# A change to a kernel

A Trainium2 kernel in raw Bass. Each change is traced through the code before it is run; then its result is given, and at the end why.

## The inputs

From the reference program:

~~~python
D_MODEL = 1024
BATCH = 1
SEQ = 512
DEPTH = 1
DEC_BATCH = 8
DEC_SEQ = 8
PAST_LEN = 1024
PAGE_SIZE = 128
HEAD_DIM = 64
MIX_WIDTH = D_MODEL
GROUP_WIDTH = MIX_WIDTH // 4
N_GROUP_HEADS = GROUP_WIDTH // HEAD_DIM
H_RWKV = N_GROUP_HEADS
H_FOX = N_GROUP_HEADS
H_MOBA = N_GROUP_HEADS
H_SB = N_GROUP_HEADS
H_ATT = H_FOX + H_MOBA + H_SB
RWKV_DECAY_RANK = 64
RWKV_A_RANK = 64
RWKV_GATE_RANK = 128
N_RWKV_COLS = 3 * GROUP_WIDTH + RWKV_DECAY_RANK + RWKV_A_RANK + RWKV_GATE_RANK
N_IN = N_RWKV_COLS + 3 * H_ATT * HEAD_DIM + H_FOX
D_FF = 4 * D_MODEL
MOBA_BLOCK = 256
MOBA_TOPK = 3
Q_BLOCK = 128
MOBA_Q_BLOCK = 64
RMS_EPS = 1e-6
RWKV_GN_EPS = 64e-5
RWKV_DECAY_OFFSET = 0.5
FORGET_BIAS = 3.0
POOL_NUM = 5
POOL_DEN = 4
kernel_name = 'hybrid_rwkv7_fox_moba_stickbreaking_step'
~~~

The reference program's inputs, by name, type and shape:

~~~text
x_prompt: float32 [1, 512, 1024]
x_sample: float32 [8, 8, 1024]
cache_kv: float32 [1, 80, 128, 2, 12, 64]
cache_logf: float32 [1, 80, 128, 4]
state_wkv: float32 [1, 8, 4, 64, 64]
state_shift: float32 [1, 8, 1024]
page_table: int32 [8, 8]
attn_norm: float32 [1, 1024]
w_in: float32 [1, 1024, 3332]
rwkv_mu: float32 [1, 1024]
rwkv_w0: float32 [1, 256]
rwkv_w_up: float32 [1, 64, 256]
rwkv_a0: float32 [1, 256]
rwkv_a_up: float32 [1, 64, 256]
rwkv_g_up: float32 [1, 128, 256]
rwkv_k_k: float32 [1, 256]
rwkv_k_a: float32 [1, 256]
rwkv_r_k: float32 [1, 4, 64]
rwkv_gn_w: float32 [1, 256]
rwkv_gn_b: float32 [1, 256]
q_norm: float32 [1, 8, 64]
k_norm: float32 [1, 8, 64]
b_forget: float32 [1, 4]
w_out: float32 [1, 1024, 1024]
mlp_norm: float32 [1, 1024]
w_mlp_up: float32 [1, 1024, 4096]
w_mlp_down: float32 [1, 4096, 1024]
~~~

## The kernel

This version passes the check below. Parts that the changes do not touch are left out, as marked.

~~~python
from contextlib import ExitStack
import numpy as np
import concourse.bass as bass
from concourse import mybir
F32 = mybir.dt.float32
I32 = mybir.dt.int32
F32R = mybir.dt.float32r
ALU = mybir.AluOpType
ACT = mybir.ActivationFunctionType
AX = mybir.AxisListType
D = 1024
SEQ, DB, DT = 512, 8, 8
NS = DB * DT
T = SEQ + NS
PAST, PAGE = 1024, 128
NPG = PAST // PAGE
HD = 64
H_ATT = 12
AW = H_ATT * HD
# ... lines 20 to 25 left out
NEG = -1e30
SP_MAX = 30.0
RMS_EPS = 1e-6
GN_EPS = 64e-5
DECAY = -float(np.exp(-0.5))
KEYS = PAST + NS
BLK = 256
NBLK = PAST // BLK
C_AN, C_MN, C_MU, C_W0, C_A0, C_KK, C_KA, C_RK, C_GW, C_GB, C_QN = 0, 8, 16, 24, 26, 28, 30, 32, 34, 36, 38
C_BM = 44
C_BF = 52
N_PRM = 56
K_ID, K_ONE, K_CAU, K_STR, K_ID64 = 0, 128, 256, 384, 512
# ... lines 39 to 46 stand in the diff
    p = np.arange(128)
    cst = np.zeros((128, N_CST), np.float32)
    cst[:, K_ID:K_ID + 128] = np.eye(128)
    cst[:, K_ONE:K_ONE + 128] = (p[:, None] // 64 == p[None, :] // 64)
    cst[:, K_CAU:K_CAU + 128] = np.where(p[None, :] <= p[:, None], 0, NEG)
    cst[:, K_STR:K_STR + 128] = np.where(p[None, :] < p[:, None], 0, NEG)
    q = p % 64
    t = np.arange(64)
    cst[:, K_ID64:K_ID64 + 64] = (q[:, None] == t[None, :])
    rc = np.zeros((128, N_RC), np.float32)
    same = q[:, None] // DT == t[None, :] // DT
    for at, keep in ((R_SU, q[:, None] < t[None, :]), (R_IU, q[:, None] <= t[None, :])):
        for c in range(NCH):
            rc[:, at + c * CH:at + (c + 1) * CH] = keep if c < NCH - 1 else keep & same
    def level(a, b, m):
        return (a // (2 * m) == b // (2 * m)) & (a // m % 2 == 1) & (b // m % 2 == 0)
    for n, m in enumerate((2, 4, 8, 16, 32)):
        rc[:, R_LEV + n * 64:R_LEV + (n + 1) * 64] = level(t[None, :], q[:, None], m)
    rc[:, R_L1:R_L1 + 64] = level(q[:, None], t[None, :], 1)
    rc[:, R_L1T:R_L1T + 64] = level(t[None, :], q[:, None], 1)
    for b in range(DB):
# ... lines 68 to 85 stand in the diff
def build(nc, d, o):
    ctx = ExitStack()
    with ctx:
        def sb(name, shape, dt=F32):
            return ctx.enter_context(nc.sbuf_tensor(name, shape, dt))
        def sem(name):
            return ctx.enter_context(nc.semaphore(name))
        cst = sb("cst", [128, N_CST])
        rc = sb("rc", [128, N_RC])
        prm = sb("prm", [128, N_PRM])
        NW = 3
        VQ = sb("VQ", [128, 7680])
# ... lines 98 to 100 left out
        with ExitStack() as before:
            W, HM, QK, AR = (before.enter_context(nc.sbuf_tensor(n, shape, F32)) for n, shape in (
# ... lines 103 to 114 left out
        PS = ctx.enter_context(nc.psum_tensor("PS", [128, 8 * 512], F32))
        ident = cst[:, K_ID:K_ID + 128]
        ones_head = cst[:, K_ONE:K_ONE + 128]
        hT = HM
        mixT = HM
        qT, kT = QK[:, 0:6, :], QK[:, 6:12, :]
        xin = VQ[:, 0:5 * D].rearrange("p (t c) -> p t c", t=5)
        V = VQ[:, 0:5 * AW].rearrange("p (t c) -> p t c", t=5)
# ... lines 123 to 131 left out
        ARf = AR[:, :, :].rearrange("p a c -> p (a c)")
# ... lines 133 to 151 left out
        nmax = small[:, 192:200]
        rsum = small[:, 200:208]
        rinv = small[:, 208:216]
        gate = small[:, 216:220]
        gsel = small[:, 220:224]
        gmin = small[:, 224:226]
        onec = small[:, 226:227]
        lfx = small[0:NS, 228:260]
        X4 = VQ[:, 5 * AW:]
        S0 = X4[:, 0:1024].rearrange("p (a b i) -> p a b i", a=2, b=DB)
# ... lines 162 to 174 stand in the diff
            nonlocal w0
            ap = Wf[:, w0:w0 + n]
            w0 += n
            return ap.rearrange(shape_str, **kw) if shape_str else ap
        cb = wpart(4 * SEQ, "p (h k) -> p h k", h=4)
        P4 = wpart(4 * 512, "p (r k) -> p r k", r=4)
        Pp = [P4[:, r, :] for r in range(4)] + [X4[:, 3136:3648]]
        PTp = wpart(2 * 512, "p (r k) -> p r k", r=2)
        Ya = wpart(2 * AW, "p (r k) -> p r k", r=2)
        T1p = wpart(2 * 512, "p (r k) -> p r k", r=2)
        T2p = wpart(520)
# ... lines 186 to 198 stand in the diff
        uf = X6[:, 2 * T:4 * T].rearrange("p (r t) -> p r t", r=2)
        in_const = sem("in_const")
        in_resid = sem("in_resid")
# ... lines 202 to 210 left out
        stored = sem("stored")
# ... lines 212 to 253 left out
        rw_done = sem("rw_done")
# ... lines 255 to 269 left out
        pv_ps = sem("pv_ps")
        pv_ev = sem("pv_ev")
        mt_ps = sem("mt_ps")
# ... lines 273 to 296 stand in the diff
        x2_std = sem("x2_std")
        x2s_ready = sem("x2s_ready")
        h2_ps = sem("h2_ps")
# ... lines 300 to 308 left out
        w_lo = sem("w_lo")
        y_ps = sem("y_ps")
        y_ready = sem("y_ready")
# ... lines 312 to 319 stand in the diff
        w_dn = d["w_mlp_down"][0].rearrange("(k p) c -> p k c", p=128)
        QC = 384
# ... lines 322 to 366 left out
        def page_at(eng, n):
            return bass.ds(eng.value_load(pt_sb[0:1, n:n + 1], min_val=0, max_val=d["cache_kv"].shape[1] - 1), 1)
# ... lines 369 to 377 left out
        UNITS = [(qt, h) for qt in range(4) for h in range(H_ATT)]
# ... lines 379 to 383 left out
        for n in range(len(STEPS)):
# ... lines 385 to 387 left out
            elif n >= R_AHEAD:
                done = (n - R_AHEAD + 1) * A_BESIDE // (len(STEPS) - R_AHEAD)
                ORDER += [("A", i) for i in range((n - R_AHEAD) * A_BESIDE // (len(STEPS) - R_AHEAD), done)]
# ... lines 391 to 396 stand in the diff
            for i, (t0, nr) in enumerate(TILES):
                sp.dma_start(xin[0:nr, i, :], xrows(i)).then_inc(in_x[i], 16)
            sp.dma_start(cst[:, :], d["cst"]).then_inc(in_const, 16)
            sp.dma_start(prm[:, :], d["prm"]).then_inc(in_const, 16)
            sp.dma_start(small[:, 128:192], d["shift0"]).then_inc(in_const, 16)
            sp.dma_start(pt_sb[:, :], d["page_table"].rearrange("(o b) n -> o (b n)", o=1)).then_inc(in_const, 16)
            sp.dma_start(rc[:, :], d["rc"]).then_inc(in_rc, 16)
            def load_w(n):
                if n >= NW:
                    sp.wait_ge(*used(n - NW))
                sp.dma_start(wview(n), pieces[n]).then_inc(in_w[n % NW], 16)
            def load_mlp(q):
                if q >= 2:
                    sp.wait_ge(w_hi, q - 1)
                    sp.wait_ge(w_lo, q - 1)
                sp.dma_start(mlp_view(Wraw, q), mlp[q]).then_inc(in_raw[q % 2], 16)
            for n in range(NW):
                load_w(n)
            sp.wait_ge(xT_ps, 5)
            sp.dma_start(lora[:, 0:256], d["lora_wa"]).then_inc(in_lora, 16)
            sp.dma_start(lora[:, 256:512], d["rwkv_g_up"][0]).then_inc(in_lora, 16)
            sp.dma_start(knorm, d["k_norm"].rearrange("l h d -> l (h d)").to_broadcast([128, 512])).then_inc(in_kn, 16)
            for n in range(NW, P_OUT):
                load_w(n)
            sp.wait_ge(qkv_ps, 30)
            sp.dma_start(Wf[:, w0 - N_PC:w0], d["pcst"]).then_inc(in_pc, 16)
            sp.wait_ge(tr_ps, 20)
            sp.wait_ge(k_out, 16 * 10)
            sp.dma_start(X4[:, 0:1024], d["s0"]).then_inc(in_s0, 16)
            sp.wait_ge(in_const, 16 * 4)
            for n in range(DB * NPG):
# ... lines 428 to 452 stand in the diff
            for q in range(2, NM):
                load_mlp(q)
            for i, (t0, nr) in enumerate(TILES):
                sp.wait_ge(y_ready, 16 + i)
                sp.dma_start(orows("y", i, 0, D), x2[0:nr, i, :]).then_inc(y_stored, 16)
            sp.wait_ge(y_stored, 16 * 5)
            sp.wait_ge(stored, 16 * (5 + 5 + 2))
            sp.wait_ge(k_out, 16 * 10)
            sp.wait_ge(shift_out, 16 * 2)
        @block.gpsimd
        def _(pool):
# ... lines 464 to 466 left out
            for g in (2, 3):
                pool.wait_ge(qk_normed, 5 * (g + 1))
                for i, (t0, nr) in enumerate(TILES):
                    c0 = (g - 2) * QC
                    pool.dma_start(orows("kv", i, c0, c0 + QC), ring[0:nr, g % 2, i, :]).then_inc(k_out, 16)
            pool.wait_ge(qkv_ev, 30)
            for i, (t0, nr) in enumerate(TILES):
                pool.dma_start(orows("kv", i, AW, 2 * AW), V[0:nr, i, :]).then_inc(stored, 16)
            pool.wait_ge(logf_ready, 1)
            for i, (t0, nr) in enumerate(TILES):
                pool.dma_start(orows("logf", i, 0, 4), logf[0:nr, 4 * i:4 * i + 4]).then_inc(stored, 16)
            pool.wait_ge(rw_done, 1)
# ... lines 479 to 489 stand in the diff
            pe.wait_ge(in_const, 16 * 4)
            for i, (t0, nr) in enumerate(TILES):
# ... lines 492 to 495 left out
                for k in range(KT):
                    last = turn(PS[:, base + k * 128:base + k * 128 + nr], xs[0:nr, i, k * 128:(k + 1) * 128],
                                ident[0:nr, 0:nr])
# ... lines 499 to 531 left out
            def head_sums(j0, slot_n):
                for a in range(2):
# ... lines 534 to 536 left out
                    src = slot(slot_n)[:, a, :]
# ... lines 538 to 549 left out
            for j in range(6):
                if j >= 2:
                    pe.wait_ge(lora_ev, j - 1)
                rows = (slice(0, 64), slice(64, 128), slice(0, 128))[j // 2]
# ... lines 554 to 589 left out
            def rwkv_products():
# ... lines 591 to 649 left out
                for a in range(2):
                    base = begin("Y", a, "U")
                    for c in range(NCH):
# ... lines 653 to 655 left out
                        if c == 8:
                            for h in (slice(0, 64), slice(64, 128)):
                                for b in range(DB):
                                    c0 = SEQ + b * DT
# ... lines 660 to 695 left out
            def scores(u):
                qt, h = UNITS[u]
                nk = (qt + 1) * 128
                if u >= 2:
                    pe.wait_ge(s_ev, u - 1)
                rows = slice(64 * (h % 2), 64 * (h % 2) + 64)
# ... lines 702 to 712 left out
            def times_v(u):
# ... lines 714 to 717 left out
                c0 = 7 * 512
# ... lines 719 to 722 left out
            def turn_y(qt):
                pe.wait_ge(pv_ev, min(12 * (qt + 1) + 1, NU))
                for n in range(2):
                    if 2 * qt + n:
                        pe.wait_ge(mt_ev, 2 * qt + n)
                    for j in range(3):
                        c0 = (3 * n + j) * 128
# ... lines 730 to 732 left out
            for what, i in ORDER:
                if what == "R":
                    next(rwkv)
                elif what == "L":
                    log_sums(i)
                elif what == "A":
# ... lines 739 to 744 left out
                        times_v(i - 7)
                    if i < NU:
# ... lines 747 to 831 stand in the diff
                for t, (t0, nr) in enumerate(TILES):
                    n = g * 5 + t
                    if n >= 8:
                        pe.wait_ge(o_ev, n - 7)
                    for k in range(KT):
                        last = mm(PS[0:nr, (n % 8) * 512:(n % 8 + 1) * 512], mixT[:, k, t0:t0 + nr],
# ... lines 838 to 900 left out
        def _(act):
            steps = [0]
            def link(ins):
                steps[0] += 1
                ins.then_inc(a_step, 1)
                act.wait_ge(a_step, steps[0])
# ... lines 907 to 916 left out
            def take(g):
                for t, (t0, nr) in enumerate(TILES):
# ... lines 919 to 921 left out
                    src = PS[0:nr, (n % 4) * 512:(n % 4) * 512 + QC]
# ... lines 923 to 944 left out
            for j in range(6):
                act.wait_ge(lora_ps, j + 1)
                dst = halves(slot((8, 9, 10)[j // 2])[:, j % 2, :])
# ... lines 948 to 969 left out
            def attend(i):
                u = i - 6
                if 0 <= u < NU:
                    nk = (UNITS[u][0] + 1) * 128
# ... lines 974 to 984 left out
                if 0 <= u < NU:
                    nk = (UNITS[u][0] + 1) * 128
                    bias = nmax[:, u % 8:u % 8 + 1]
                    x = Pp[u % NP_][:, 0:nk]
                    if is_sb(u):
                        n_sb[0] += 1
                        act.wait_ge(sb_in, n_sb[0])
                        f(x, x, ACT.Exp, bias=bias).then_inc(p_out, 1)
                    else:
                        act.wait_ge(a_in, u + 1)
                        f(x, x, ACT.Exp, bias=bias, accum_out=rsum[:, u % 8:u % 8 + 1]).then_inc(p_out, 1)
                u = i - 2
                if is_sb(u):
                    t1 = T1p[:, u % 2, 0:(UNITS[u][0] + 1) * 128]
                    act.wait_ge(a_in, u + 1)
                    link(f(t1, t1, ACT.Exp))
                    f(t1, t1, ACT.Ln, bias=1.0).then_inc(a_mid, 1)
            for what, i in ORDER:
                if what == "A":
                    attend(i)
                elif (what, i) == ("L", 2):
                    for h in range(4):
                        act.wait_ge(cb_ps, h + 1)
                        f(cb[:, h, :], PS[:, (4 + h) * 512:(5 + h) * 512], ACT.Copy).then_inc(cb_ready, 1)
                elif (what, i) == ("G", 0):
# ... lines 1010 to 1066 stand in the diff
                if q >= 2:
                    act.wait_ge(*mlp_used(q - 2))
                act.wait_ge(in_raw[q % 2], 16 * (q // 2 + 1))
                f(WH[:, q % 2, :], Wraw[:, q % 2, :], ACT.Copy).then_inc(w_hi, 1)
# ... lines 1071 to 1073 left out
            for i, (t0, nr) in enumerate(TILES):
                act.wait_ge(o_ev, 6 + i)
                f(xs[0:nr, i, :], x2[0:nr, i, :], ACT.Square, accum_out=ssq[0:nr, i:i + 1]).then_inc(x2_ssq, 1)
                act.wait_ge(x2_ssq, i + 1)
                f(rstd[:, i:i + 1], ssq[:, i:i + 1], ACT.Sqrt, scale=1.0 / D, bias=eps).then_inc(x2_std, 1)
            for i, (t0, nr) in enumerate(TILES):
                act.wait_ge(h2_f, i + 1)
                f(h2H[:, :, t0:t0 + nr], h2f[:, i % 2, :, 0:nr], ACT.Copy).then_inc(h2_hi, 1)
# ... lines 1082 to 1099 left out
        def _(dve):
            steps = [0]
            def link(ins):
                steps[0] += 1
                ins.then_inc(v_step, 1)
                dve.wait_ge(v_step, steps[0])
            tt, ts, stt = nc.vector.tensor_tensor, nc.vector.tensor_scalar, nc.vector.scalar_tensor_tensor
            copy, red, recip = nc.vector.tensor_copy, nc.vector.tensor_reduce, nc.vector.reciprocal
            MUL, ADD, SUB, MAX, MIN = ALU.mult, ALU.add, ALU.subtract, ALU.max, ALU.min
# ... lines 1109 to 1142 left out
            for m in range(8):
                ins = stt(xm[:, m, :], xm[:, m, :], col(C_MU + m), pT[:, m, :], MUL, ADD)
# ... lines 1145 to 1164 left out
            def norm_scale(g):
# ... lines 1166 to 1168 left out
                for t, (t0, nr) in enumerate(TILES):
                    x = ring[0:nr, g % 2, t, 0:nh * HD]
                    x3 = x.rearrange("p (h c) -> p h c", c=HD)
                    ins = tt(x3, x3, qrs[0:nr, t, 0:nh].unsqueeze(2).to_broadcast([nr, nh, HD]), MUL)
# ... lines 1173 to 1280 left out
            def rwkv_steps():
# ... lines 1282 to 1342 left out
                for c in range(1, 8):
# ... lines 1344 to 1346 left out
                    dst = chunked(5)[:, :, c + 1, :] if c < 7 else sfin
                    tt(dst, src, chunked(3)[:, :, c, :], ADD).then_inc(c_ev, 1)
                    yield
                for a in range(2):
                    src = take("U", a)
# ... lines 1352 to 1363 left out
                for a in range(2):
                    link(tt(S0[:, a], S0[:, a], pc[:, a, 8:16].unsqueeze(2).to_broadcast([128, DB, 64]), MUL))
                    src = take("SS", a)
# ... lines 1367 to 1393 left out
            def front(u):
                qt, h = UNITS[u]
                nk = (qt + 1) * 128
# ... lines 1397 to 1412 left out
            def mid(u):
                qt, h = UNITS[u]
                nk = (qt + 1) * 128
# ... lines 1416 to 1423 left out
            def take_out(u):
# ... lines 1425 to 1428 left out
                src = PS[:, 7 * 512:7 * 512 + 64]
                dst = Ya[:, qt % 2, h * HD:(h + 1) * HD]
# ... lines 1431 to 1434 left out
                else:
                    copy(dst, src).then_inc(pv_ev, 1)
            rwkv, norm = rwkv_steps(), rwkv_end()
            for what, i in ORDER:
                if what == "R":
                    next(rwkv)
                elif what == "L":
                    log_sums(i)
                elif what == "G" and i:
                    next(norm)
                elif what == "A":
# ... lines 1446 to 1448 left out
                        front(i - 1)
                    if 0 <= i - 7 < NU:
                        take_out(i - 7)
# ... lines 1452 to 1526 stand in the diff
                t0, nr = TILES[t]
                dve.wait_ge(o_ps, n + 1)
                x = x2[0:nr, t, g * 512:(g + 1) * 512]
                tt(x, x, PS[0:nr, (n % 8) * 512:(n % 8 + 1) * 512], ADD).then_inc(o_ev, 1)
# ... lines 1531 to 1575 left out
def kernel(**inputs):
# ... lines 1577 to 1579 left out
    cst, rc, sc, pcst = constants()
# ... lines 1581 to 1613 left out
~~~

## The check

Each version is built for the chip and then run in the instruction-level simulator with its race detector on. The run must end, and the outputs must be finite and agree with the reference within bounds. A version can fail by a data race, a semaphore race, a deadlock, NaN or inf, wrong values, a read of memory that it has not written, or a refusal by the build. The simulator fills memory that was never written with NaN and refuses most reads of bytes that still belong to an earlier tile.

## Change 1, to the kernel above

~~~diff
--- before.py
+++ after.py
@@ -39,8 +39,9 @@
 N_CST = 576
 R_SU, R_IU, R_LEV, R_L1, R_L1T, R_BM = 0, 576, 1152, 1472, 1536, 1600
 N_RC = 2112
-S_MASK, S_HB, S_IOTA, S_QBD = 0, 512, 768, 772
+S_MASK, S_HB, S_IOTA, S_QBD = 0, 256, 512, 516
 N_SC = S_QBD
+NG_B = 4
 R_AHEAD, A_BESIDE = 12, 44
 N_PC = 512 + 64
 def constants():
@@ -68,18 +69,19 @@
         rc[:, R_BM + b * 64:R_BM + (b + 1) * 64] = (t // DT == b)
     sc = np.zeros((128, N_SC), np.float32)
     pcst = np.zeros((128, N_PC), np.float32)
-    r = p % DT
-    strict = (p // 32 == 2)
-    for b in range(DB):
-        own = t[None, :] // DT == b
-        s = t[None, :] % DT
-        ok = own & np.where(strict[:, None], s < r[:, None], s <= r[:, None])
-        sc[:, S_MASK + b * 64:S_MASK + (b + 1) * 64] = np.where(ok, 0, NEG)
+    r, owner = p % DT, p // 32
+    for g in range(2):
+        for strict in range(2):
+            seen = (t[None, :] % DT < r[:, None]) if strict else (t[None, :] % DT <= r[:, None])
+            ok = (t[None, :] // DT == 4 * g + owner[:, None]) & seen
+            c0 = S_MASK + (2 * g + strict) * 64
+            sc[:, c0:c0 + 64] = np.where(ok, 0, NEG)
+        for row in range(32):
+            sc[row, S_HB + g * 128:S_HB + (g + 1) * 128] = np.where((4 * g + owner == row // 4) & (p % 32 // DT == row % 4), -1, 0)
     for h in range(4):
         pcst[h, h * 128:(h + 1) * 128] = -1
     for b in range(DB):
         for h in range(4):
-            sc[4 * b + h, S_HB + 32 * b + 8 * h:S_HB + 32 * b + 8 * h + 8] = -1
             pcst[4 * b + h, 512:576] = (t // DT == b)
     sc[:, S_IOTA:S_IOTA + 4] = np.arange(1, 5)
     return cst, rc, sc, pcst
@@ -162,13 +164,13 @@
         hexp = X4[:, 1024:2048].rearrange("p (a b i) -> p a b i", a=2, b=DB)
         uexp = AR[:, 7, 0:1024].rearrange("p (a b i) -> p a b i", a=2, b=DB)
         sfin = X4[:, 3648:3776].rearrange("p (a i) -> p a i", a=2)
-        NKR = 4
+        NKR = 8
         Kr = ARf[:, 0:NKR * AW].rearrange("p (r c) -> p r c", r=NKR)
-        Vr = ARf[:, NKR * AW:(NKR + NPG) * AW].rearrange("p (r c) -> p r c", r=NPG)
-        at0 = (NKR + NPG) * AW
+        Vr = ARf[:, NKR * AW:2 * NKR * AW].rearrange("p (r c) -> p r c", r=NKR)
+        at0 = 2 * NKR * AW
         Call = X4[0:32, 2048:2048 + KEYS]
         cT = X4[0:4, 3136:3136 + SEQ]
-        qbd = rc[:, S_QBD:S_QBD + 384].rearrange("p (g c q) -> p g c q", g=2, c=6)
+        qbd = rc[:, S_QBD:S_QBD + 6 * DB * 32].rearrange("p (j b q) -> p j b q", j=6, b=DB)
         NP_ = 5
         w0 = 3 * 2 * T
         def wpart(n, shape_str=None, **kw):
@@ -186,13 +188,14 @@
         hot = wpart(512)
         own = wpart(NS)
         assert w0 <= NW * 4096
-        KTb = ARf[:, at0:at0 + 3072].rearrange("p (g c k) -> p g c k", g=2, c=6)
-        Z = ARf[0:96, at0 + 3072:at0 + 3072 + 2 * KEYS].rearrange("p (g k) -> p g k", g=2)
-        T1 = ARf[0:96, at0 + 5248:at0 + 5248 + KEYS]
-        T2 = ARf[0:96, at0 + 6336:at0 + 6336 + KEYS + 4]
-        PTs = ARf[:, at0 + 7500:at0 + 7500 + 9 * 96].rearrange("p (k r) -> p k r", k=9)
-        Ys = ARf[0:96, at0 + 8364:at0 + 8364 + 256]
-        assert at0 + 8364 + 256 <= 16 * 2 * T
+        Z = [[ARf[:, at0 + x * KEYS:at0 + (x + 1) * KEYS] for x in range(3)],
+             [VQ[:, 0:KEYS], VQ[:, KEYS:2 * KEYS], X4[:, 0:KEYS]]]
+        T1 = ARf[:, at0 + 3 * KEYS:at0 + 4 * KEYS]
+        T2 = ARf[:, at0 + 4 * KEYS:at0 + 5 * KEYS + 1]
+        assert at0 + 5 * KEYS + 1 <= 16 * 2 * T and 2 * KEYS <= 4 * AW
+        KTr = [QK[:, c, 0:512] for c in range(4)]
+        PTr = [QK[:, 4 + c, 0:3 * 128] for c in range(3)]
+        Ys = X4[:, KEYS:KEYS + AW]
         X6 = VQ[:, 5 * D:]
         h2f = X6[:, 0:2048].rearrange("p (r k t) -> p r k t", r=2, k=8)
         relu = X6[:, 0:2 * T].rearrange("p (r t) -> p r t", r=2)
@@ -273,24 +276,24 @@
         mt_ev = sem("mt_ev")
         kt_ps = sem("kt_ps")
         kt_ev = sem("kt_ev")
-        sg_ps = sem("sg_ps")
-        ss_ps = sem("ss_ps")
+        kt_used = sem("kt_used")
         qbd_ready = sem("qbd_ready")
         call_ready = sem("call_ready")
-        z_old = sem("z_old")
-        z_new = sem("z_new")
-        z_abs = sem("z_abs")
+        zh_ev = sem("zh_ev")
+        zn_ps = sem("zn_ps")
+        zn_ev = sem("zn_ev")
+        z_low = sem("z_low")
         z_ln = sem("z_ln")
         z_max = sem("z_max")
         z_sb = sem("z_sb")
         z_exp = sem("z_exp")
-        pn_ready = sem("pn_ready")
+        zr_ready = sem("zr_ready")
         spt_ps = sem("spt_ps")
         spt_ev = sem("spt_ev")
         spv_ps = sem("spv_ps")
-        spv_ev = sem("spv_ev")
         ys_ready = sem("ys_ready")
         yt_ps = sem("yt_ps")
+        yt_ev = sem("yt_ev")
         o_ps = sem("o_ps")
         o_ev = sem("o_ev")
         x2_ssq = sem("x2_ssq")
@@ -312,8 +315,8 @@
         in_x = [sem(f"in_x{i}") for i in range(5)]
         in_w = [sem(f"in_w{i}") for i in range(NW)]
         in_raw = [sem(f"in_raw{i}") for i in range(2)]
-        in_k = [sem(f"in_k{i}") for i in range(NKR)]
-        in_v = [sem(f"in_v{i}") for i in range(NPG)]
+        in_k = [sem(f"in_k{i}") for i in range(2)]
+        in_v = [sem(f"in_v{i}") for i in range(2)]
         w_in = d["w_in"][0].rearrange("(k p) c -> p k c", p=128)
         w_out = d["w_out"][0].rearrange("(k p) c -> p k c", p=128)
         w_up = d["w_mlp_up"][0].rearrange("(k p) c -> p k c", p=128)
@@ -391,6 +394,20 @@
         ORDER.append(("G", 0))
         for n in range(max(NG, NA - done)):
             ORDER += [("A", done + n)] * (done + n < NA) + [("G", n + 1)] * (n < NG)
+        NB_G = DB // NG_B
+        NU_K = NPG * 3
+        NJ = NPG + 1
+        D_ORDER = [("K", u) for u in range(NU_K)] + [("N", 0)]
+        for p in range(NPG):
+            D_ORDER += [("K", NU_K + 3 * p + x) for x in range(3)]
+            if p >= NPG // 2:
+                D_ORDER += [("V", 2 * (p - NPG // 2) + n) for n in range(2)]
+        D_ORDER += [("N", 1), ("V", NPG), ("V", NJ), ("F", 0)]
+        D_ORDER += [("V", NJ + 1 + j) for j in range(NJ + 1)] + [("F", 1)]
+        def unit_of(u):
+            s, x = divmod(u, 3)
+            g, p = divmod(s, NPG)
+            return s, g, p, x
         block = ctx.enter_context(nc.Block())
         @block.sync
         def _(sp):
@@ -428,25 +445,27 @@
                 b, p = divmod(n, NPG)
                 sp.dma_start(Call[4 * b:4 * b + 4, p * PAGE:(p + 1) * PAGE],
                              d["logf_t"][page_at(sp, n), :, :].rearrange("n h t -> (n h) t")).then_inc(in_lf, 16)
-            def load_k(n):
-                src = d["cache_kv"][0, page_at(sp, n), :, 0, :, :].rearrange("n t h c -> (n t) (h c)")
-                if n >= NKR:
-                    sp.wait_ge(kt_ps, 2 * (n - NKR + 1))
-                sp.dma_start(Kr[:, n % NKR, :], src).then_inc(in_k[n % NKR], 16)
+            def load_k(s):
+                g, p = divmod(s, NPG)
+                if s >= 2:
+                    sp.wait_ge(kt_ps, 6 * (s - 1))
+                for bb in range(NG_B):
+                    src = d["cache_kv"][0, page_at(sp, (NG_B * g + bb) * NPG + p), :, 0, :, :].rearrange("n t h c -> (n t) (h c)")
+                    sp.dma_start(Kr[:, (s % 2) * NG_B + bb, :], src).then_inc(in_k[s % 2], 16)
             sp.wait_ge(c_ps, AT["U", 1] + 1)
-            for n in range(NKR):
-                load_k(n)
+            load_k(0)
             sp.wait_ge(masked_ready, 2)
             sp.dma_start(rc[:, 0:N_SC], d["sc"]).then_inc(in_sc, 16)
-            for n in range(NKR, DB * NPG):
-                load_k(n)
-                if n == 2 * NPG:
+            sp.wait_ge(rw_done, 1)
+            for s in range(1, NB_G * NPG):
+                load_k(s)
+                if s == 12:
                     sp.wait_ge(mt_ps, 8)
                     for m in range(P_OUT, P_OUT + 2):
                         load_w(m)
                     for q in range(2):
                         load_mlp(q)
-            sp.wait_ge(spv_ps, DB)
+            sp.wait_ge(spv_ps, NB_G * NJ)
             sp.wait_ge(stored, 16 * 12)
             for i, (t0, nr) in enumerate(TILES):
                 sp.dma_start(x2[0:nr, i, :], xrows(i)).then_inc(in_resid, 16)
@@ -479,11 +498,13 @@
             pool.dma_start(o["wkv_prompt"], X4[:, 3648:3776]).then_inc(stored, 16)
             pool.dma_start(o["wkv_sample"], X4[:, 0:1024]).then_inc(stored, 16)
             pool.wait_ge(in_const, 16 * 4)
-            for n in range(DB * NPG):
-                src = d["cache_kv"][0, page_at(pool, n), :, 1, :, :].rearrange("n t h c -> (n t) (h c)")
-                if n >= NPG:
-                    pool.wait_ge(spv_ps, n // NPG)
-                pool.dma_start(Vr[:, n % NPG, :], src).then_inc(in_v[n % NPG], 16)
+            for s in range(NB_G * NPG):
+                g, p = divmod(s, NPG)
+                if s >= 2:
+                    pool.wait_ge(spv_ps, NJ * ((s - 2) // NPG) + (s - 2) % NPG + 1)
+                for bb in range(NG_B):
+                    src = d["cache_kv"][0, page_at(pool, (NG_B * g + bb) * NPG + p), :, 1, :, :].rearrange("n t h c -> (n t) (h c)")
+                    pool.dma_start(Vr[:, (s % 2) * NG_B + bb, :], src).then_inc(in_v[s % 2], 16)
         @block.tensor
         def _(pe):
             mm, turn = nc.tensor.matmul, nc.tensor.transpose
@@ -747,85 +768,99 @@
                         scores(i)
                     if 0 <= i - 5 < NU:
                         turn_p(i - 5)
-            def turn_pages(b, g):
-                for n in (b * NPG + 2 * g, b * NPG + 2 * g + 1):
-                    pe.wait_ge(in_k[n % NKR], 16 * (n // NKR + 1))
-                    for q in range(2):
-                        m = 2 * n + q
-                        if m >= 3:
-                            pe.wait_ge(kt_ev, m - 2)
-                        base = (3 + m % 3) * 512
-                        for c in range(3):
-                            last = turn(PS[:, base + c * 128:base + (c + 1) * 128],
-                                        Kr[:, n % NKR, (3 * q + c) * 128:(3 * q + c + 1) * 128], ident)
-                        last.then_inc(kt_ps, 1)
-            def sampled_scores(b):
-                turn_pages(b, 0)
-                if b >= 1:
-                    pe.wait_ge(z_old, b)
-                    pe.wait_ge(z_new, b)
-                if b >= 2:
-                    turn_result(b - 2)
-                pe.wait_ge(qbd_ready, b + 1)
-                for g in range(NPG // 2):
-                    if g + 1 < NPG // 2:
-                        turn_pages(b, g + 1)
-                    pe.wait_ge(kt_ev, 2 * (b * NPG + 2 * g + 2))
-                    n = b * NPG // 2 + g
+            def turn_keys(u):
+                s, g, p, x = unit_of(u)
+                if x == 0:
+                    pe.wait_ge(in_k[s % 2], 64 * (s // 2 + 1))
+                for m in (2 * u, 2 * u + 1):
+                    if m >= 2:
+                        pe.wait_ge(kt_ev, m - 1)
+                    for bb in range(NG_B):
+                        last = turn(PS[:, (m % 2) * 512 + bb * 128:(m % 2) * 512 + (bb + 1) * 128],
+                                    Kr[:, (s % 2) * NG_B + bb, (m % 6) * 128:(m % 6 + 1) * 128], ident)
+                    last.then_inc(kt_ps, 1)
+            def z_bank(x, c0, c1):
+                return PS[:, (3 + x) * 512 + c0:(3 + x) * 512 + c1]
+            def score_keys(u):
+                s, g, p, x = unit_of(u)
+                hn, pp = divmod(s, 4)
+                if pp == 0 and hn:
+                    pe.wait_ge(zh_ev, 3 * (hn - 1) + x + 1)
+                    if p == 0:
+                        pe.wait_ge(zn_ev, g)
+                if pp == 0 and x == 0:
+                    mm(z_bank(0, 0, 512), rc[0:32, S_HB + 128 * g:S_HB + 128 * (g + 1)], Call[:, p * PAGE:p * PAGE + 512],
+                       start=True, stop=False)
+                pe.wait_ge(kt_ev, 2 * u + 2)
+                for k in range(2):
+                    for bb in range(NG_B):
+                        last = mm(z_bank(x, pp * 128, (pp + 1) * 128)[32 * bb:32 * bb + 32], qbd[:, 2 * x + k, NG_B * g + bb, :],
+                                  KTr[(2 * u + k) % 4][:, bb * 128:(bb + 1) * 128],
+                                  start=(k == 0 and x > 0), stop=(k == 1 and (x > 0 or pp == 3)))
+                    last.then_inc(kt_used, 1)
+            def score_new(g):
+                for x in range(3):
+                    pe.wait_ge(zh_ev, 3 * (2 * g + 1) + x + 1)
+                    if x == 0:
+                        mm(z_bank(0, 0, NS), rc[0:32, S_HB + 128 * g:S_HB + 128 * (g + 1)], Call[:, PAST:KEYS],
+                           start=True, stop=False)
                     for k in range(2):
-                        for x in range(3):
-                            mm(PS[32 * x:32 * x + 32, g * 256:(g + 1) * 256], qbd[:, b % 2, 2 * x + k, :],
-                               KTb[:, n % 2, 2 * x + k, :], start=(k == 0), stop=(k == 1 and x > 0))
-                    if b == 0 and g == 0:
-                        pe.wait_ge(call_ready, 1)
-                    mm(PS[0:32, g * 256:(g + 1) * 256], rc[0:32, S_HB + 32 * b:S_HB + 32 * b + 32],
-                       Call[:, g * 256:(g + 1) * 256], start=False, stop=True).then_inc(sg_ps, 1)
-                for k in range(2):
-                    for x in range(3):
-                        mm(PS[32 * x:32 * x + 32, PAST:KEYS], qbd[:, b % 2, 2 * x + k, :],
-                           kT[:, 2 * x + k, SEQ:T], start=(k == 0), stop=(k == 1 and x > 0))
-                mm(PS[0:32, PAST:KEYS], rc[0:32, S_HB + 32 * b:S_HB + 32 * b + 32], Call[:, PAST:KEYS],
-                   start=False, stop=True).then_inc(ss_ps, 1)
-            def sampled_values(b):
-                pe.wait_ge(pn_ready, b + 1)
-                for jj in range(2):
-                    n = 2 * b + jj
-                    if n:
-                        pe.wait_ge(spt_ev, n)
-                    for j in range(5 * jj, min(5 * jj + 5, 9)):
-                        nk = min(128, KEYS - j * 128)
-                        base = 7 * 512 + (j % 5) * 96
-                        last = turn(PS[0:nk, base:base + 96], Z[:, b % 2, j * 128:j * 128 + nk], ident[0:96, 0:96])
-                    last.then_inc(spt_ps, 1)
-                pe.wait_ge(spt_ev, 2 * b + 2)
-                for p in range(NPG):
-                    pe.wait_ge(in_v[p], 16 * (b + 1))
-                if b >= 1:
-                    pe.wait_ge(spv_ev, 4 * b)
-                for j in range(NPG + 1):
-                    for x in range(3):
-                        v = (Vr[:, j, x * 256:(x + 1) * 256] if j < NPG
-                             else V[0:NS, 4, x * 256:(x + 1) * 256])
-                        p = PTs[:, j, 32 * x:32 * x + 32] if j < NPG else PTs[0:NS, 8, 32 * x:32 * x + 32]
-                        last = mm(PS[32 * x:32 * x + 32, 6 * 512:6 * 512 + 256], p, v, start=(j == 0), stop=(j == NPG))
+                        last = mm(z_bank(x, 0, NS), qbd[:, 2 * x + k, NG_B * g:NG_B * (g + 1), :], kT[:, 2 * x + k, SEQ:T],
+                                  start=(k == 0 and x > 0), stop=(k == 1))
+                last.then_inc(zn_ps, 1)
+            def turn_probs(g, j):
+                n = NJ * g + j
+                nk = min(128, KEYS - j * 128)
+                if j == 0:
+                    pe.wait_ge(z_exp, 3 * (g + 1))
+                if n:
+                    pe.wait_ge(spt_ev, n)
+                for x in range(3):
+                    last = turn(PS[0:nk, 2 * 512 + x * 128:2 * 512 + (x + 1) * 128], Z[g][x][:, j * 128:j * 128 + nk], ident)
+                last.then_inc(spt_ps, 1)
+            def times_values(g, j):
+                n = NJ * g + j
+                nk = min(128, KEYS - j * 128)
+                s = NPG * g + j
+                pe.wait_ge(spt_ev, n + 1)
+                if j < NPG:
+                    pe.wait_ge(in_v[s % 2], 64 * (s // 2 + 1))
+                if g and j == 0:
+                    pe.wait_ge(yt_ev, 4 * g)
+                for x in range(3):
+                    for bb in range(NG_B):
+                        rows = slice(32 * bb, 32 * bb + 32)
+                        v = Vr[:, (s % 2) * NG_B + bb, x * 256:(x + 1) * 256] if j < NPG else V[0:NS, 4, x * 256:(x + 1) * 256]
+                        last = mm(PS[rows, 6 * 512 + x * 256:6 * 512 + (x + 1) * 256],
+                                  PTr[n % 3][0:nk, x * 128 + 32 * bb:x * 128 + 32 * bb + 32], v,
+                                  start=(j == 0 and x != 1), stop=(j == NPG), skip_group_check=True)
                 last.then_inc(spv_ps, 1)
-            def turn_result(b):
-                pe.wait_ge(ys_ready, b + 1)
-                for k in range(2):
-                    last = turn(PS[:, 6 * 512 + 256 + 96 * k:6 * 512 + 352 + 96 * k], Ys[:, k * 128:(k + 1) * 128],
-                                ident[0:96, 0:96])
+            def turn_result(g):
+                pe.wait_ge(ys_ready, 3 * g + 3)
+                for i in range(6):
+                    last = turn(PS[:, 6 * 512 + i * 128:6 * 512 + (i + 1) * 128], Ys[:, i * 128:(i + 1) * 128], ident)
                 last.then_inc(yt_ps, 1)
             pe.wait_ge(mt_ev, 8)
             pe.wait_ge(in_sc, 16)
-            for b in range(DB + 1):
-                if b < DB:
-                    sampled_scores(b)
+            pe.wait_ge(qbd_ready, 1)
+            pe.wait_ge(call_ready, 1)
+            for what, i in D_ORDER:
+                if what == "K":
+                    turn_keys(i)
+                    if i % NU_K:
+                        score_keys(i - 1)
+                elif what == "N":
+                    score_keys(NU_K * (i + 1) - 1)
+                    score_new(i)
+                elif what == "V":
+                    g, j = divmod(i, NJ + 1)
+                    if j < NJ:
+                        turn_probs(g, j)
+                    if j:
+                        times_values(g, j - 1)
                 else:
-                    turn_result(DB - 2)
-                if b >= 1:
-                    sampled_values(b - 1)
-            turn_result(DB - 1)
-            pe.wait_ge(spv_ev, 4 * DB)
+                    turn_result(i)
+            pe.wait_ge(yt_ev, 4 * NB_G)
             pe.wait_ge(rw_done, 1)
             for g in range(2):
                 w_wait(pe, P_OUT + g)
@@ -1010,57 +1045,57 @@
                     act.wait_ge(c_ev, len(STEPS))
                     f(slot(3), slot(3), ACT.Sqrt, bias=gneps).then_inc(gnstd_ready, 1)
                     nc.scalar.preload_act_table_set("natural_log_exp_and_others")
-            def take_pages(b, pages):
-                if b >= DB:
-                    return
-                for p in pages:
-                    n = b * NPG + p
-                    g = n // 2
-                    if g >= 2 and p % 2 == 0:
-                        act.wait_ge(sg_ps, g - 1)
-                    for q in range(2):
-                        m = 2 * n + q
-                        act.wait_ge(kt_ps, m + 1)
-                        base = (3 + m % 3) * 512
-                        f(KTb[:, g % 2, 3 * q:3 * q + 3, (p % 2) * 128:(p % 2 + 1) * 128],
-                          PS[:, base:base + 384].rearrange("p (c k) -> p c k", c=3), ACT.Copy).then_inc(kt_ev, 1)
-            def scale_result(b):
-                act.wait_ge(spv_ps, b + 1)
-                if b >= 1:
-                    act.wait_ge(yt_ps, b)
-                f(Ys, PS[0:96, 6 * 512:6 * 512 + 256], ACT.Copy, scale=rinv[0:96, b % 2:b % 2 + 1]).then_inc(ys_ready, 1)
-            def take_values(b):
-                act.wait_ge(yt_ps, b + 1)
-                c0 = SEQ + b * DT
+            def take_keys(u):
+                for m in (2 * u, 2 * u + 1):
+                    act.wait_ge(kt_ps, m + 1)
+                    if m >= 4:
+                        act.wait_ge(kt_used, m - 3)
+                    f(KTr[m % 4], PS[:, (m % 2) * 512:(m % 2 + 1) * 512], ACT.Copy).then_inc(kt_ev, 1)
+            def softplus(g):
+                act.wait_ge(z_low, g + 1)
+                link(f(T1, T1, ACT.Exp))
+                f(T1, T1, ACT.Ln, bias=1.0).then_inc(z_ln, 1)
+            def soft_exp(g, x):
+                act.wait_ge(z_max, 2 * g + x + 1)
+                f(Z[g][x], Z[g][x], ACT.Exp, bias=nmax[:, 3 * g + x:3 * g + x + 1],
+                  accum_out=rsum[:, 2 * g + x:2 * g + x + 1]).then_inc(z_exp, 1)
+            def stick_exp(g):
+                act.wait_ge(z_sb, g + 1)
+                f(Z[g][2], T1, ACT.Exp, bias=nmax[:, 3 * g + 2:3 * g + 3]).then_inc(z_exp, 1)
+            def take_result(g):
+                act.wait_ge(spv_ps, NJ * (g + 1))
+                act.wait_ge(zr_ready, g + 1)
+                for x in range(3):
+                    src = PS[:, 6 * 512 + x * 256:6 * 512 + (x + 1) * 256]
+                    scale = rinv[:, 2 * g + x:2 * g + x + 1] if x < 2 else 1.0
+                    f(Ys[:, x * 256:(x + 1) * 256], src, ACT.Copy, scale=scale).then_inc(ys_ready, 1)
+                act.wait_ge(yt_ps, g + 1)
+                c0 = SEQ + g * NG_B * DT
+                src = PS[:, 6 * 512:6 * 512 + 6 * 128].rearrange("p (x k b h q) -> p x k b h q", x=3, k=2, b=NG_B, h=4)
                 for k in range(2):
-                    src = PS[:, 6 * 512 + 256 + 96 * k:6 * 512 + 352 + 96 * k].rearrange("p (x h q) -> p x h q", x=3, h=4)
                     for hf in range(2):
                         rows = slice(64 * hf, 64 * hf + 64)
-                        f(mixT[rows, 2 + k:8:2, c0:c0 + DT], src[rows, :, 2 * k + hf, :], ACT.Copy).then_inc(spv_ev, 1)
-            take_pages(0, range(NPG))
-            for b in range(DB):
-                z = Z[:, b % 2, :]
-                act.wait_ge(ss_ps, b + 1)
-                if b >= 2:
-                    act.wait_ge(spt_ps, 2 * (b - 1))
-                f(z[:, 0:PAST], PS[0:96, 0:PAST], ACT.Copy).then_inc(z_old, 1)
-                act.wait_ge(z_abs, b + 1)
-                link(f(T1[64:96, :], T1[64:96, :], ACT.Exp))
-                f(T1[64:96, :], T1[64:96, :], ACT.Ln, bias=1.0).then_inc(z_ln, 1)
-                if b >= 1:
-                    scale_result(b - 1)
-                take_pages(b + 1, range(0, 2))
-                if b >= 1:
-                    take_values(b - 1)
-                take_pages(b + 1, range(2, 4))
-                act.wait_ge(z_max, b + 1)
-                f(z[0:64], z[0:64], ACT.Exp, bias=nmax[0:64, 0:1], accum_out=rsum[0:64, 0:1]).then_inc(z_exp, 1)
-                take_pages(b + 1, range(4, 6))
-                act.wait_ge(z_sb, b + 1)
-                f(z[64:96], T1[64:96, :], ACT.Exp, bias=nmax[64:96, 0:1]).then_inc(z_exp, 1)
-                take_pages(b + 1, range(6, NPG))
-            scale_result(DB - 1)
-            take_values(DB - 1)
+                        dst = mixT[rows, 2 + k:8:2, c0:c0 + NG_B * DT].rearrange("p x (b q) -> p x b q", b=NG_B)
+                        f(dst, src[rows, :, k, :, 2 * k + hf, :], ACT.Copy).then_inc(yt_ev, 1)
+            for what, i in D_ORDER:
+                if what == "K":
+                    take_keys(i)
+                    if i == NU_K + 1:
+                        softplus(0)
+                    elif i == NU_K + 4:
+                        soft_exp(0, 0)
+                    elif i == NU_K + 7:
+                        soft_exp(0, 1)
+                    elif i == NU_K + 11:
+                        stick_exp(0)
+                elif (what, i) == ("N", 1):
+                    softplus(1)
+                    soft_exp(1, 0)
+                elif what == "F":
+                    take_result(i)
+                    if i == 0:
+                        soft_exp(1, 1)
+                        stick_exp(1)
             def split_hi(q):
                 if q >= NM:
                     return
@@ -1452,75 +1487,75 @@
             dve.wait_ge(mt_ps, 8)
             link(nc.vector.memset(qbd[:, :, :, :], 0.0))
             link(nc.vector.memset(T2[:, 0:1], 0.0))
-            link(nc.vector.memset(rinv[64:96, 0:2], 1.0))
+            for k in range(2):
+                for hf in range(2):
+                    rows = slice(64 * hf, 64 * hf + 64)
+                    q0 = 16 * k + 8 * hf
+                    ins = copy(qbd[rows, k:6:2, :, q0:q0 + 8],
+                               qT[rows, k:6:2, SEQ:T].rearrange("p j (b q) -> p j b q", b=DB))
+                    if (k, hf) != (1, 1):
+                        link(ins)
+            ins.then_inc(qbd_ready, 1)
             dve.wait_ge(in_lf, 16 * DB * NPG)
             dve.wait_ge(in_sc, 16)
             nc.vector.tensor_tensor_scan(Call, onec[0:32].to_broadcast([32, KEYS]), Call, 0.0, MUL, ADD).then_inc(call_ready, 1)
-            def spread_q(b):
-                if b >= 2:
-                    dve.wait_ge(ss_ps, b - 1)
-                c0 = SEQ + b * DT
-                for k in range(2):
-                    for hf in range(2):
-                        rows = slice(64 * hf, 64 * hf + 64)
-                        q0 = 16 * k + 8 * hf
-                        ins = copy(qbd[rows, b % 2, k:6:2, q0:q0 + 8], qT[rows, k:6:2, c0:c0 + DT])
-                        if (k, hf) != (1, 1):
-                            link(ins)
-                ins.then_inc(qbd_ready, 1)
-            def take_new(b):
-                dve.wait_ge(ss_ps, b + 1)
-                if b >= 2:
-                    dve.wait_ge(spt_ps, 2 * (b - 1))
-                tt(Z[:, b % 2, PAST:KEYS], PS[0:96, PAST:KEYS], rc[0:96, S_MASK + 64 * b:S_MASK + 64 * b + 64],
-                   ADD).then_inc(z_new, 1)
-            def sampled_softmax(b):
-                z = Z[:, b % 2, :]
-                dve.wait_ge(z_old, b + 1)
-                dve.wait_ge(z_new, b + 1)
-                if b:
-                    dve.wait_ge(z_exp, 2 * b)
-                ts(T1[64:96, :], z[64:96], SP_MAX, None, MIN).then_inc(z_abs, 1)
-                m = slice(32, 64)
-                old = z[m, 0:PAST].rearrange("p (n k) -> p n k", n=NBLK)
-                link(red(gate[m], old, AX.X, ADD))
-                link(red(gmin[m, 0:1], gate[m], AX.X, MIN))
-                link(ts(gsel[m], gate[m], gmin[m, 0:1], None, ALU.is_equal))
-                link(tt(gsel[m], gsel[m], rc[m, S_IOTA:S_IOTA + NBLK], MUL))
-                link(red(gmin[m, 1:2], gsel[m], AX.X, MAX))
-                link(ts(gsel[m], gsel[m], gmin[m, 1:2], NEG, ALU.is_equal, MUL))
-                link(tt(old, old, gsel[m].unsqueeze(2).to_broadcast([32, NBLK, BLK]), ADD))
-                red(nmax[0:64, 0:1], z[0:64], AX.X, MAX, negate=True).then_inc(z_max, 1)
-                dve.wait_ge(z_ln, b + 1)
-                s = slice(64, 96)
-                link(tt(T1[s], z[s], T1[s], MAX))
-                link(nc.vector.tensor_tensor_scan(T2[s, 1:KEYS + 1], onec[s].to_broadcast([32, KEYS]), T1[s], 0.0, MUL, ADD))
-                link(tt(T1[s], z[s], T2[s, 0:KEYS], ADD))
-                ts(nmax[s, 0:1], T2[s, KEYS:KEYS + 1], -1.0, None, MUL).then_inc(z_sb, 1)
-                dve.wait_ge(z_exp, 2 * b + 2)
-                if b >= 2:
-                    dve.wait_ge(ys_ready, b - 1)
-                recip(rinv[0:64, b % 2:b % 2 + 1], rsum[0:64, 0:1]).then_inc(pn_ready, 1)
-            def take_turned_p(b):
-                for jj in range(2):
-                    dve.wait_ge(spt_ps, 2 * b + jj + 1)
-                    if b and jj == 0:
-                        dve.wait_ge(spv_ps, b)
-                    if jj == 0:
-                        copy(PTs[:, 0:5, :], PS[:, 7 * 512:7 * 512 + 480].rearrange("p (j r) -> p j r", j=5)).then_inc(spt_ev, 1)
-                    else:
-                        link(copy(PTs[:, 5:8, :], PS[:, 7 * 512:7 * 512 + 288].rearrange("p (j r) -> p j r", j=3)))
-                        copy(PTs[0:NS, 8, :], PS[0:NS, 7 * 512 + 288:7 * 512 + 384]).then_inc(spt_ev, 1)
-            spread_q(0)
-            for b in range(DB + 1):
-                if b + 1 < DB:
-                    spread_q(b + 1)
-                if b < DB:
-                    take_new(b)
-                if b >= 1:
-                    take_turned_p(b - 1)
-                if b < DB:
-                    sampled_softmax(b)
+            def take_scores(u):
+                s, g, p, x = unit_of(u)
+                dve.wait_ge(kt_used, 2 * u + 2)
+                if g and (p, x) == (3, 0):
+                    dve.wait_ge(stored, 16 * 12)
+                copy(Z[g][x][:, (p - 3) * 128:(p + 1) * 128], PS[:, (3 + x) * 512:(4 + x) * 512]).then_inc(zh_ev, 1)
+            def take_new(g):
+                dve.wait_ge(zn_ps, g + 1)
+                for x in range(3):
+                    c0 = S_MASK + (2 * g + (x == 2)) * 64
+                    ins = tt(Z[g][x][:, PAST:KEYS], PS[:, (3 + x) * 512:(3 + x) * 512 + NS], rc[:, c0:c0 + NS], ADD)
+                    if x < 2:
+                        link(ins)
+                ins.then_inc(zn_ev, 1)
+            def sampled_softmax(g):
+                zf, zm, zs = Z[g]
+                dve.wait_ge(zh_ev, 6 * (g + 1))
+                dve.wait_ge(zn_ev, g + 1)
+                if g:
+                    dve.wait_ge(z_exp, 3 * g)
+                ts(T1, zs, SP_MAX, None, MIN).then_inc(z_low, 1)
+                red(nmax[:, 3 * g:3 * g + 1], zf, AX.X, MAX, negate=True).then_inc(z_max, 1)
+                old = zm[:, 0:PAST].rearrange("p (n k) -> p n k", n=NBLK)
+                link(red(gate, old, AX.X, ADD))
+                link(red(gmin[:, 0:1], gate, AX.X, MIN))
+                link(ts(gsel, gate, gmin[:, 0:1], None, ALU.is_equal))
+                link(tt(gsel, gsel, rc[:, S_IOTA:S_IOTA + NBLK], MUL))
+                link(red(gmin[:, 1:2], gsel, AX.X, MAX))
+                link(ts(gsel, gsel, gmin[:, 1:2], NEG, ALU.is_equal, MUL))
+                link(tt(old, old, gsel.unsqueeze(2).to_broadcast([128, NBLK, BLK]), ADD))
+                red(nmax[:, 3 * g + 1:3 * g + 2], zm, AX.X, MAX, negate=True).then_inc(z_max, 1)
+                dve.wait_ge(z_ln, g + 1)
+                link(tt(T1, zs, T1, MAX))
+                link(nc.vector.tensor_tensor_scan(T2[:, 1:KEYS + 1], onec.to_broadcast([128, KEYS]), T1, 0.0, MUL, ADD))
+                link(tt(T1, zs, T2[:, 0:KEYS], ADD))
+                ts(nmax[:, 3 * g + 2:3 * g + 3], T2[:, KEYS:KEYS + 1], -1.0, None, MUL).then_inc(z_sb, 1)
+                dve.wait_ge(z_exp, 3 * g + 2)
+                recip(rinv[:, 2 * g:2 * g + 2], rsum[:, 2 * g:2 * g + 2]).then_inc(zr_ready, 1)
+            def take_turned_p(g, j):
+                n = NJ * g + j
+                nk = min(128, KEYS - j * 128)
+                dve.wait_ge(spt_ps, n + 1)
+                if n >= 3:
+                    dve.wait_ge(spv_ps, n - 2)
+                copy(PTr[n % 3][0:nk, :], PS[0:nk, 2 * 512:2 * 512 + 3 * 128]).then_inc(spt_ev, 1)
+            for what, i in D_ORDER:
+                if what == "K":
+                    if i % NU_K and unit_of(i - 1)[2] % 4 == 3:
+                        take_scores(i - 1)
+                elif what == "N":
+                    take_scores(NU_K * (i + 1) - 1)
+                    take_new(i)
+                    sampled_softmax(i)
+                elif what == "V":
+                    g, j = divmod(i, NJ + 1)
+                    if j < NJ:
+                        take_turned_p(g, j)
             dve.wait_ge(in_resid, 16 * 5)
             for n in range(10):
                 g, t = divmod(n, 5)
~~~

### Trace

1. The hunks in order.
   - Constants: `S_MASK, S_HB, S_IOTA, S_QBD = 0, 256, 512, 516`, `NG_B = 4`. The masks and the log-forget selectors are rebuilt for two groups of four sequences.
   - Buffers: `NKR = 8`; Vr also has eight rows; `qbd` covers all sequences; Z has three [128, 1088] tiles per group; KTr and PTr lie in QK, Ys in X4.
   - Semaphores: `sg_ps`, `ss_ps`, `z_old`, `z_new`, `z_abs`, `pn_ready` and `spv_ev` go. `kt_used`, `zh_ev`, `zn_ps`, `zn_ev`, `z_low`, `zr_ready` and `yt_ev` come. `in_k` and `in_v` become pairs.
   - `D_ORDER` is a shared order for PE, ACT and DVE.
   - The sp and pool loads move four pages per step.
   - PE, ACT and DVE bodies are rewritten: banks 0-1 take key turns, 2 turned probabilities, 3-5 scores, 6-7 results.

2. Do the regions fit? `qbd` ends at 516 + 6·8·32 = 2052, under N_RC = 2112. Kr is ARf 0..6144 and Vr 6144..12288. T2 ends at 12288 + 5·1088 + 1 = 17729, under 16·2·576 = 18432. Ys ends at X4 1856, before Call at 2048. Z[1][0:2] ends at VQ 2176, so `V[0:NS, 4, ...]` at 3072 stays intact.

3. Are overwritten bytes released? `load_k(0)` fills ARf 0..3072, the old Kr range, after the old `c_ps` wait. Later K rows and all V rows wait for `rw_done`. The readers of AR slots 8 to 10 stand in omitted lines, so that part is not decidable here. Z[1] overwrites stored V and wkv bytes; `dve.wait_ge(stored, 16 * 12)` at `(p, x) == (3, 0)` covers those DMAs. KTr and PTr use only prompt columns 0..512 of QK. PE reaches its first key turn after the prompt work, and those turns gate the ACT copies.

4. Key ring. For u = 0, m = 0 and 1 go to banks 0 and 1 with no `kt_ev` wait. At u = 2, m = 4 waits `kt_ev` 3, which says that m = 2 was read. ACT at m = 4 waits `kt_used` 1, releasing KTr[0]. For u = 47, m = 94 waits `kt_ev` 93 and ACT waits `kt_used` 91, which score 45 already supplied (92). Page step s = 2 waits `kt_ps` 6, the end of s = 0. Four DMAs of 16 give the 64 in `64 * (s // 2 + 1)`, and a slot's next batch starts only after PE passed the previous full count, so the count cannot be mixed.

5. Score banks. For x = 0 one start matmul seeds all 512 columns of bank 3 and the key products add without start. For x > 0 each 128-column group starts and ends before the next, so a start clears bits but no unfinished sum. `take_scores` runs at u = 9, 10, 11, then 21, 22, 23. PE at s = 4 waits `zh_ev` 1, 2, 3; at s = 8 it waits 4, 5, 6 and `zn_ev` 1. These match.

6. Result banks. x = 0 starts bank 6; x = 1 has no start and finds cleared bits, so it overwrites; x = 2 starts bank 7. PSUM's written-bit rule, as the Trainium skill gives it, permits this with disjoint columns. Output quadrant 96 is new, and the skill lists 96 among the legal column starts. How the builder treats it is not visible.

7. Can group 0's softmax stall the order? DVE in `("N", 0)` ends on `dve.wait_ge(z_exp, 2)`. ACT supplies it with `soft_exp(0, 0)` at K 28 and `soft_exp(0, 1)` at K 31. PE through K 31 needs `zh_ev` 6 and `zn_ev` 1, both raised before the softmax starts. `stick_exp(0)` at K 35 brings `z_exp` to 3, and V 0 comes after K 38. Group 0 progresses.

8. Does group 1 progress likewise? Before `("N", 1)`, the loop `2 * (p - NPG // 2) + n` for p = 4..7 gives V 0..7. DVE has then run `take_turned_p(0, 0..7)`, so `spt_ev` = 8. PE has run `times_values(0, 0..6)`, so `spv_ps` = 7. The tail is N 1, V 8, V 9, F 0, then V 10 onward.

9. DVE at N 1 runs `take_scores(47)`, `take_new(1)` and `sampled_softmax(1)`. Its `z_exp` wait of 3 holds. ACT at N 1 runs `softplus(1)` and `soft_exp(1, 0)`, making `z_ln` 2 and `z_exp` 4. DVE raises `z_max` and `z_sb`, then meets `dve.wait_ge(z_exp, 3 * g + 2)`, which is 5.

10. Who supplies the fifth? `soft_exp(1, 1)` stands in ACT's `"F"` branch with i == 0, after `take_result(0)`. That begins `act.wait_ge(spv_ps, NJ * (g + 1))`, which is 9.

11. Can PE reach `spv_ps` 9? At V 8 `turn_probs(0, 8)` waits `spt_ev` 8 and passes, and `times_values(0, 7)` waits 8 and raises `spv_ps` to 8. At V 9 `times_values(0, 8)` has n = 8 and waits `spt_ev` 9. The ninth increment comes from DVE's `take_turned_p(0, 8)`, at V 8, behind N 1 in DVE's program.

12. Is there another source or path? `z_exp` is raised only by ACT's three exponentials per group, `spt_ev` only by `take_turned_p`, `spv_ps` only by `times_values`. The cycle is DVE (`z_exp` 5) → ACT (`spv_ps` 9) → PE (`spt_ev` 9) → DVE. DVE instructions behind a waiting one do not pass it, and no timing removes the cycle.

13. Remaining places. `yt_ev` 4 before `times_values(1, 0)` and `ys_ready` 3 before `turn_result(0)` are consistent, yet lie beyond the stall. Pool's V load for s = 8 waits `spv_ps` 7, which is reached; s = 9 waits 8, also reached.

14. The certain fault is the three-engine cycle at the end of group 1's softmax, met on every schedule. Unseen AR readers and the quadrant-96 output are only lesser possibilities that could come earlier. The forecast is a deadlock, with `z_exp` at 4, `spv_ps` at 8 and `spt_ev` at 8.

Verdict before the run: it deadlocks (chance of passing: 3 in 100).

### Result

The version deadlocked.

~~~text
DeadlockException: Deadlock detected!
simulate(): machine quiescent with 41 timeline(s) still parked — deadlock:
  Core 0: DVE waits for ACT, ACT waits for PE, PE waits for DVE.
  Core 0: DVE is stuck at I-12148 (Reciprocal, kernel.py:1539): z_exp (Sem186) is 4 and must be >= 5. ACT I-1
~~~

## Trying a fix

Steps 10 to 12 found this cycle: DVE's `Reciprocal` needs `z_exp` 5, printed as 4, behind ACT's `take_result(0)`. Moving both exponentials to `N 1` supplies it. Separately, `x2` likely overlays `Ys`, so its load also needs `yt_ps` 2.

~~~diff
--- before.py
+++ after.py
@@ -467,4 +467,5 @@
                         load_mlp(q)
             sp.wait_ge(spv_ps, NB_G * NJ)
+            sp.wait_ge(yt_ps, NB_G)
             sp.wait_ge(stored, 16 * 12)
             for i, (t0, nr) in enumerate(TILES):
@@ -1092,9 +1093,8 @@
                     softplus(1)
                     soft_exp(1, 0)
+                    soft_exp(1, 1)
+                    stick_exp(1)
                 elif what == "F":
                     take_result(i)
-                    if i == 0:
-                        soft_exp(1, 1)
-                        stick_exp(1)
             def split_hi(q):
                 if q >= NM:
~~~

`soft_exp(1, 1)` needs `z_max` 4 and `stick_exp(1)` needs `z_sb` 2; DVE raises both before its `z_exp` 5 wait. It can then reach V 8 and raise `spt_ev` to 9. The added `yt_ps` wait follows the last read of `Ys` and feeds no sampled-attention step. No buffer or counter changes. The main risk is a fault in group 1, the result copies or the unseen later overlays, which the stall hid. Chance of passing: 77 in 100.

The patched version passed the check.

The patched version passes, so the run confirms that the ring is gone; it was not run on a chip. The patch cures the fault. `soft_exp(1, 1)` alone supplies `z_exp` 5; `stick_exp(1)` could have stayed behind `take_result(0)`. Group 0's result copies now queue behind both exponentials, and the residual loads wait for `turn_result(1)`. That added `yt_ps` wait guesses at the left-out `x2`, and no run tested it alone. DVE's reciprocal could be moved past V 8 instead.

## Why change 1 failed

The rule comes from the code: a wait must not stand ahead of work on its own engine that its increment depends on. Before the change, DVE ran `take_turned_p(b - 1)` ahead of `sampled_softmax(b)`, so the copies that PE needed for the earlier result never queued behind the new softmax's waits.

A chip would hang too: the Trainium skill's page on debugging hangs names unsatisfiable semaphore waits as a cause.

The trace in hindsight. Steps 9 to 12 decided it, and they hold. The `spt_ev` and `spv_ps` values of the forecast are not printed in the message but follow from the code. Step 3 left the AR readers open on left-out lines and step 6 the builder's treatment of quadrant 96; the patched version was built and passed, so the build does not refuse it. Step 2 tested `Ys` only against `Call`, not against the residual reload. Whether `x2` overlaps `Ys` stays open, since its definition is left out and no run tested the added wait alone.

To carry over. When several engines walk one shared order list, take each late wait in a long helper, here the `z_exp` wait for a reciprocal, and follow its increment back through the other engines to see that it needs nothing queued behind that wait.
